# A change to a kernel

A Trainium2 kernel in Tile. Each change is traced through the code before it is run; then its result is given, and at the end why.

## The inputs

From the reference program:

~~~python
D_MODEL = 1024
BATCH = 1
SEQ = 1024
DEPTH = 1
MEM_LEN = 256
N_BRANCH = 4
BRANCH_WIDTH = D_MODEL // 4
RW_HEADS = 4
RW_HEAD_DIM = BRANCH_WIDTH // RW_HEADS
RW_DECAY_RANK = 64
RW_AAA_RANK = 64
RW_GATE_RANK = 160
RW_LN_EPS = 64e-5
RW_SHIFT_COLS = 3 * BRANCH_WIDTH + RW_DECAY_RANK + RW_AAA_RANK + RW_GATE_RANK
CONV_CH = BRANCH_WIDTH
CONV_WIDTH = 31
GLA_HEADS = 4
GLA_DK = BRANCH_WIDTH // 2 // GLA_HEADS
GLA_DV = BRANCH_WIDTH // GLA_HEADS
GLA_GATE_RANK = 16
GLA_TAU = 16.0
GLA_CHUNK = 64
GLA_EPS = 1e-5
FOX_HEADS = 4
FOX_HEAD_DIM = BRANCH_WIDTH // FOX_HEADS
FOX_BLOCK = 128
XA_HEADS = 4
XA_HEAD_DIM = D_MODEL // XA_HEADS
D_FF = ((8 * D_MODEL + 3 * 256 - 1) // (3 * 256)) * 256
ALPHA = (2.0 * DEPTH) ** 0.25
BETA = (8.0 * DEPTH) ** -0.25
LN_EPS = 1e-5
D_IN = sum(COL_SIZES)
kernel_name = "hybrid_rwkv7_conv_gla_fox_deepnorm"
_first_inputs = setup_inputs
_narrow_inputs = setup_inputs
~~~

The reference program's inputs, by name, type and shape:

~~~text
x: float32 [1, 1024, 1024]
mem: float32 [1, 256, 1024]
w_in: float32 [1, 1024, 7220]
rw_mu: float32 [1, 1056]
rw_w0: float32 [1, 256]
rw_w2: float32 [1, 64, 256]
rw_a0: float32 [1, 256]
rw_a2: float32 [1, 64, 256]
rw_g2: float32 [1, 160, 256]
rw_kk: float32 [1, 256]
rw_ka: float32 [1, 256]
rw_rk: float32 [1, 4, 64]
rw_ln_g: float32 [1, 256]
rw_ln_b: float32 [1, 256]
rw_up: float32 [1, 256, 1024]
cv_w: float32 [1, 31, 256]
cv_b: float32 [1, 256]
cv_ln_g: float32 [1, 256]
cv_ln_b: float32 [1, 256]
cv_up: float32 [1, 256, 1024]
gla_a2: float32 [1, 16, 128]
gla_ab: float32 [1, 128]
gla_ln_g: float32 [1, 256]
gla_up: float32 [1, 256, 1024]
fox_bf: float32 [1, 4]
fox_up: float32 [1, 256, 1024]
gate_b: float32 [1, 4, 1024]
w_out: float32 [1, 1024, 1024]
xa_wq: float32 [1, 1024, 1024]
xa_wk: float32 [1, 1024, 1024]
xa_wv: float32 [1, 1024, 1024]
xa_wo: float32 [1, 1024, 1024]
ffn_w1: float32 [1, 1024, 2816]
ffn_w3: float32 [1, 1024, 2816]
ffn_w2: float32 [1, 2816, 1024]
ln_g: float32 [1, 3, 1024]
ln_b: float32 [1, 3, 1024]
~~~

## The kernel

This version passes the check below. Parts that the changes do not touch are left out, as marked.

~~~python
import math
from contextlib import ExitStack
import numpy as np
import concourse.bass as bass
import concourse.tile as tile
from concourse import mybir
from concourse._compat import with_exitstack
F32 = mybir.dt.float32
F32R = mybir.dt.float32r
BF16 = mybir.dt.bfloat16
U32 = mybir.dt.uint32
AF = mybir.ActivationFunctionType
ALU = mybir.AluOpType
PSUM = bass.MemoryType.PSUM
DRAM = bass.MemoryType.DRAM
P = 128
T = 1024
D = 1024
KD = D // P
TH = 512
MEM = 256
NFF = 2816 // P
ALPHA = 2.0 ** 0.25
LN_EPS = 1e-5
RW_EPS = 64e-5
GLA_EPS = 1e-5
DSCALE = -math.exp(-0.5)
RW_BLOCKS = ["r0", "r1", "k0", "k1", "v0", "v1", "xwa", "xg", "misc"]
ST_BLOCKS = ["cb0", "ca0", "cb1", "ca1", "gq", "gk", "gv0", "gv1", "gr0", "gr1",
             "fq0", "fk0", "fv0", "fq1", "fk1", "fv1"]
BLOCKS = RW_BLOCKS + ST_BLOCKS
PC = {}
# ... lines 33 to 38 left out
NPC = _n
CC = {}
# ... lines 41 to 45 left out
NCC = _n
LEVELS = (16, 32)
def _consts():
    i = np.arange(P)
    s, t = i[:, None], i[None, :]
    c = np.zeros((P, NCC), np.float32)
    def put(name, a):
        c[:, CC[name]:CC[name] + a.shape[1]] = a
    put("ident", np.eye(P))
    put("bones", (s // 64 == t // 64) / 64.0)
    put("ones256", np.full((P, P), 1.0 / 256.0))
    put("ones1k", np.full((P, P), 1.0 / 1024.0))
    put("ce", DSCALE * np.concatenate([(s <= t) * 1.0 - (s <= 63), (s < t) * 1.0 - (s <= 63)], 1))
    same = s // 64 == t // 64
    put("gce", np.concatenate([same & (s <= t), same & (s > t)], 1) / 16.0)
    put("tri", (s <= t) * 1.0)
    put("id2", (s % 64 == np.arange(64)[None, :]) * 1.0)
    m = np.zeros((P, 3 * P), np.uint32)
    m[:, :P] = t > s
    m[:, P:2 * P] = t >= s
    m[:, 2 * P:] = same & (t >= s)
    lv = np.zeros((P, 4 * P), np.float32)
    for n, b in enumerate(LEVELS):
        lv[:, n * P:(n + 1) * P] = (s // (2 * b) == t // (2 * b)) & (s // b % 2 == 1) & (t // b % 2 == 0)
    lv[:, 2 * P:3 * P] = (t > s) * -1e38
    return c, m, lv
@with_exitstack
def hybrid_kernel(ctx, tc, io, out, dbg=None):
    nc = tc.nc
    dbg = dbg or {}
    mm = nc.tensor.matmul
    tt = nc.vector.tensor_tensor
    stt = nc.vector.scalar_tensor_tensor
    tsc = nc.vector.tensor_scalar
    act = nc.scalar.activation
    def dump(name, ap, sl=None):
        if name in dbg:
            o = dbg[name]
            nc.sync.dma_start(o if sl is None else o[sl], ap)
    cp = ctx.enter_context(tc.tile_pool(name="cp", bufs=1))
    wp = ctx.enter_context(tc.tile_pool(name="wp", bufs=2))
    pA = ctx.enter_context(tc.tile_pool(name="pA", bufs=16))
    pB = ctx.enter_context(tc.tile_pool(name="pB", bufs=9))
    pM = ctx.enter_context(tc.tile_pool(name="pM", bufs=8))
    stg = ctx.enter_context(tc.tile_pool(name="stg", bufs=3))
    dp = ctx.enter_context(tc.tile_pool(name="dp", bufs=1, space=DRAM))
    psg = ctx.enter_context(tc.tile_pool(name="psg", bufs=4, space=PSUM))
    cst = cp.tile([P, NCC], F32, tag="cst", name="cst")
    par = cp.tile([P, NPC], F32, tag="par", name="par")
    msk = cp.tile([P, 3 * P], U32, tag="msk", name="msk")
    lvl = cp.tile([P, 4 * P], BF16, tag="lvl", name="lvl")
    w2a = cp.tile([P, 256], F32, tag="w2a", name="w2a")
    lora = cp.tile([P, 256], F32, tag="lora", name="lora")
    g2a = cp.tile([P, 256], F32, tag="g2a", name="g2a")
    identb = cp.tile([P, P], BF16, tag="identb", name="identb")
    epsc = cp.tile([P, 2], F32, tag="epsc", name="epsc")
    def C(name, w=P):
        return cst[:, CC[name]:CC[name] + w]
    def pc(name, i=0):
        return par[:, PC[name] + i:PC[name] + i + 1]
    ident = C("ident")
    def load_consts():
# ... lines 108 to 114 left out
        lv = stg.tile([P, TH], F32, tag="stg", name="lvf")
# ... lines 116 to 118 left out
        nc.vector.memset(epsc[:, 0:1], LN_EPS)
        nc.vector.memset(epsc[:, 1:2], RW_EPS)
    def split(hi, lo, src):
        nc.scalar.copy(hi, src)
        tt(out=lo, in0=src, in1=hi.bitcast(F32), op=ALU.subtract)
    def weight(src, pool=wp, th="whi", tl="wlo"):
        raw = wp.tile([P, D], F32, tag="raw", name="wraw")
        nc.sync.dma_start(raw, src)
        hi = pool.tile([P, D], F32R, tag=th, name="whi")
        lo = pool.tile([P, D], F32R, tag=tl, name="wlo")
        split(hi, lo, raw)
        return hi, lo
    def mm3(ps, pairs, start=True, stop=True):
        n = len(pairs)
        for i, (lh, ll, rh, rl) in enumerate(pairs):
            mm(ps, lhsT=lh, rhs=rh, start=start and i == 0, stop=False)
        for i, (lh, ll, rh, rl) in enumerate(pairs):
            mm(ps, lhsT=ll, rhs=rh, start=False, stop=False)
            mm(ps, lhsT=lh, rhs=rl, start=False, stop=stop and i == n - 1)
    def rsqrt_newton(dst, v, pool, tag, eps=None):
        w = dst.shape
        ln = pool.tile(list(w), F32, tag=tag, name="rs_ln")
        if eps is None:
            act(ln, v, AF.Ln)
        else:
            act(ln, v, AF.Ln, bias=epsc[:, eps:eps + 1])
        act(dst, ln, AF.Exp, scale=-0.5)
        e = 0.0 if eps is None else (LN_EPS, RW_EPS)[eps]
        tt(out=ln, in0=dst, in1=dst, op=ALU.mult)
        stt(out=ln, in0=v, scalar=e, in1=ln, op0=ALU.add, op1=ALU.mult)
        tsc(out=ln, in0=ln, scalar1=-0.5, scalar2=1.5, op0=ALU.mult, op1=ALU.add)
        tt(out=dst, in0=dst, in1=ln, op=ALU.mult)
    def hs(hf):
        return slice(hf * TH, (hf + 1) * TH)
    w_first = weight(io["wblk"][0])
    nc.sync.dma_start(par, io["params"])
    xraw = [pM.tile([P, T], F32, tag="M", name="xraw") for _ in range(KD)]
    xh = [pA.tile([P, T], F32R, tag="A", name="xh") for _ in range(KD)]
    xl = [pA.tile([P, T], F32R, tag="A", name="xl") for _ in range(KD)]
    for hf in range(2):
# ... lines 159 to 162 left out
    def project(src, evac, w=None):
        wh, wl = w or weight(src)
        for hf in range(2):
            ps = psg.tile([P, TH], F32, tag="g", name="ps_g")
            mm3(ps, [(wh[:, k * P:(k + 1) * P], wl[:, k * P:(k + 1) * P],
                      xh[k][:, hs(hf)], xl[k][:, hs(hf)]) for k in range(KD)])
            evac(hf, ps)
    rkv = {n: [pB.tile([P, 2, TH], F32, tag="B", name=f"{n}{hf}") for hf in range(2)] for n in "rkv"}
    lo_in = {n: pB.tile([P, T], F32, tag="B", name=n) for n in ("xwa", "xg", "misc")}
    fz_d = dp.tile([4, T], F32, tag="fz_d", name="fz_d")
    gz_d = dp.tile([16, T], F32, tag="gz_d", name="gz_d")
    def shift_dst(n, hf):
        if n in lo_in:
            return lo_in[n][:, hs(hf)]
        return rkv[n[0]][hf][:, int(n[1]), :]
    for bi, n in enumerate(RW_BLOCKS):
        raw = pM.tile([P, T], F32, tag="M", name="praw")
# ... lines 180 to 182 left out
        tt(out=d0[:, 1:TH], in0=raw[:, 0:TH - 1], in1=raw[:, 1:TH], op=ALU.subtract)
        tt(out=d1, in0=raw[:, TH - 1:T - 1], in1=raw[:, TH:T], op=ALU.subtract)
# ... lines 185 to 190 left out
        for hf in range(2):
# ... lines 192 to 194 left out
    st_d = {n: dp.tile([P, T], F32, tag="st_" + n, name="st_" + n)
            for n in ("cu0", "cu1") + tuple(ST_BLOCKS[4:])}
    y_d = [dp.tile([2, P, T], F32, tag=f"y_d{b}", name=f"y_d{b}") for b in range(4)]
    def rwkv(t1, ps1):
        def ps(shape, name):
            return ps1.tile(shape, F32, tag="s", name=name)
        AT = [t1.tile([P, 4, P], F32, tag=f"AT{c}", name=f"AT{c}") for c in range(4)]
        sc = {n: t1.tile([P, 4, P], F32, tag=n, name=n) for n in ("ArbT", "AakT", "ArkT")}
        for t in AT + list(sc.values()):
            nc.gpsimd.memset(t, 0.0)
        GS = 16 * P + 16
        im_a = [dp.tile([32 * GS], F32, tag=f"im_a{c}", name=f"im_a{c}") for c in range(4)]
        im_x = [[dp.tile([32 * GS], F32, tag=f"im_x{c}{j}", name=f"im_x{c}{j}") for j in range(2)]
                for c in range(4)]
        def whole(d):
            return d.rearrange("(h x) -> h x", x=8 * GS)[:, 0:P * P].rearrange("h (s t) -> s h t", t=P)
        def diag(d):
            return d.rearrange("(g x) -> g x", x=GS)[:, 0:16 * P].rearrange(
                "g (s t) -> g s t", t=P)[:, :, 0:16]
# ... lines 214 to 219 left out
        def lvm(n):
            return lvl[:, n * P:(n + 1) * P].unsqueeze(1).broadcast_to([P, 4, P])
        def half(hf):
# ... lines 223 to 225 left out
            th = t1.tile([P, TH], F32, tag="th", name="th")
            act(th[0:64], xwa[0:64], AF.Tanh)
            nc.gpsimd.memset(th[64:65], 1.0)
            a = pM.tile([P, 2, TH], F32, tag="M", name="a")
# ... lines 230 to 233 left out
            kk = pM.tile([P, 2, TH], F32, tag="M", name="kk")
            sq = pM.tile([P, 2, TH], F32, tag="M", name="sq")
# ... lines 236 to 242 left out
            rs = pM.tile([P, 2, TH], F32, tag="M", name="rs")
            rsqrt_newton(rs, sq, pM, "M")
            tt(out=kk, in0=kk, in1=rs, op=ALU.mult)
            nb = pM.tile([P, 2, TH], F32, tag="M", name="nb")
            stt(out=nb, in0=kk, scalar=-1.0, in1=a, op0=ALU.mult, op1=ALU.mult)
            kmod = pM.tile([P, 2, TH], F32, tag="M", name="kmod")
# ... lines 249 to 252 left out
            rk = pM.tile([P, 2, TH], F32, tag="M", name="rk")
# ... lines 254 to 256 left out
            ecl = t1.tile([P, 4, 2], F32, tag="ecl", name="ecl", bufs=2)
            bm = t1.tile([P, 4, 2], F32, tag="bm", name="bm", bufs=2)
            G = pM.tile([P, 4, 256], F32, tag="M", name="G")
            for c in range(4):
# ... lines 261 to 263 left out
                sg = t1.tile([P, 256], F32, tag="sg", name="sg", bufs=2)
# ... lines 265 to 268 left out
                ee = t1.tile([P, 2, 256], F32, tag="ee", name="ee")
                act(ee, q, AF.Exp)
                en = t1.tile([P, 2, P], F32, tag="en", name="en")
# ... lines 272 to 296 left out
            y = pM.tile([P, 2, TH], F32, tag="M", name="y")
# ... lines 298 to 300 left out
        def chunk(hf, c, r, kk, nb, kmod, v, y, ecl, bm):
            cs = slice(c * P, (c + 1) * P)
            first = hf == 0 and c == 0
            X = t1.tile([P, 4, P], F32, tag="X", name="X")
            nc.sync.dma_start(X, whole(im_x[c][0]))
            XT = t1.tile([P, 4, P], F32, tag="XT", name="XT")
            nc.sync.dma_start(XT, whole(im_x[c][1]))
            S = None
            if not first:
                dd = t1.tile([P, 2], F32, tag="dd", name="dd")
                tt(out=dd, in0=bm[:, c], in1=st["ecl"], op=ALU.mult)
                S = t1.tile([P, 2, 64], F32, tag="S", name="S")
# ... lines 313 to 320 left out
            bk = t1.tile([P, 4, P], F32, tag="bk", name="bk")
# ... lines 322 to 326 left out
            vr = t1.tile([P, 2, P], F32, tag="vr", name="vr")
            nc.scalar.copy(vr, q[:, 0:2])
            PA = t1.tile([P, 4, P], F32, tag="PA", name="PA")
# ... lines 330 to 338 left out
            def vh(h):
                return vr[:, h % 2, 64 * (h // 2):64 * (h // 2) + 64]
# ... lines 341 to 344 left out
            A = AT[c]
            for n in range(2):
# ... lines 347 to 349 left out
                T1 = t1.tile([P, 4, P], F32, tag="T1", name="T1")
# ... lines 351 to 363 left out
            T1 = t1.tile([P, 4, 64], F32, tag="T1", name="T1")
# ... lines 365 to 372 left out
            UW = t1.tile([P, 4, P], F32, tag="UW", name="UW")
            nc.scalar.copy(UW, q)
            q = ps([P, 2, P], "ps_q")
# ... lines 376 to 378 left out
            QT = t1.tile([P, 2, P], F32, tag="QT", name="QT")
# ... lines 380 to 384 left out
            GT = t1.tile([P, 2, 64], F32, tag="GT", name="GT")
# ... lines 386 to 394 left out
            spre = t1.tile([P, 2, 64], F32, tag="spre", name="spre")
# ... lines 396 to 406 left out
        def finish(hf, rk, v, xg, misc, y):
            act(xg, xg, AF.Sigmoid)
            act(misc[0:32], misc[0:32], AF.Sigmoid)
            for p in range(2):
                q = ps([P, TH], "ps_mu")
                mm(q, lhsT=C("bones"), rhs=y[:, p], start=True, stop=True)
                tt(out=y[:, p], in0=y[:, p], in1=q, op=ALU.subtract)
            sq = pM.tile([P, 2, TH], F32, tag="M", name="ysq")
            act(sq, y, AF.Square)
            for p in range(2):
                q = ps([P, TH], "ps_var")
                mm(q, lhsT=C("bones"), rhs=sq[:, p], start=True, stop=True)
                rs = stg.tile([P, TH], F32, tag="stg", name="yrs")
                rsqrt_newton(rs, q, stg, "stg", eps=1)
                tt(out=y[:, p], in0=y[:, p], in1=rs, op=ALU.mult)
                nc.gpsimd.tensor_scalar(out=y[:, p], in0=y[:, p], scalar1=pc("rwg", p), scalar2=pc("rwb", p),
                                        op0=ALU.mult, op1=ALU.add)
            for p in range(2):
                q = ps([P, TH], "ps_bo")
                mm(q, lhsT=C("bones"), rhs=rk[:, p], start=True, stop=True)
                bo = stg.tile([P, TH], F32, tag="stg", name="bo")
                stt(out=bo, in0=q, scalar=64.0, in1=v[:, p], op0=ALU.mult, op1=ALU.mult)
                tt(out=y[:, p], in0=y[:, p], in1=bo, op=ALU.add)
                q = ps([P, TH], "ps_g2")
                mm(q, lhsT=g2a[:, p * P:(p + 1) * P], rhs=xg, start=True, stop=False)
                mm(q, lhsT=lora[0:32, p * P:(p + 1) * P], rhs=misc[0:32], start=False, stop=True)
                o = stg.tile([P, TH], F32, tag="stg", name="yo")
                tt(out=o, in0=y[:, p], in1=q, op=ALU.mult)
                nc.sync.dma_start(y_d[0][p, :, hs(hf)], o)
                dump("y_rw", o, (p, slice(None), hs(hf)))
        for hf in range(2):
            half(hf)
    def stage_projections(s2):
        sig = {}
        def evac(n):
            def f(hf, ps):
                t = s2.tile([P, TH], F32, tag="stg2", name="stg2")
                if n[:2] == "cb":
                    act(t, ps, AF.Sigmoid)
                    sig[hf] = t
                    return
                if n[:2] == "ca":
                    tt(out=t, in0=ps, in1=sig[hf], op=ALU.mult)
                    dst = st_d["cu" + n[2]]
                elif n[:2] == "fq":
                    act(t, ps, AF.Copy, scale=0.125)
                    dst = st_d[n]
                else:
                    nc.scalar.copy(t, ps)
                    dst = st_d[n]
                nc.sync.dma_start(dst[:, hs(hf)], t)
            return f
        for i, n in enumerate(ST_BLOCKS):
            project(io["wblk"][len(RW_BLOCKS) + i], evac(n))
    with ExitStack() as es:
        s2 = es.enter_context(tc.tile_pool(name="s2", bufs=4))
        t1 = es.enter_context(tc.tile_pool(name="t1", bufs=1))
        ps1 = es.enter_context(tc.tile_pool(name="ps1", bufs=4, space=PSUM))
        rwkv(t1, ps1)
        stage_projections(s2)
    def log_sigmoid(dst, x, tmp):
        act(tmp, x, AF.Abs)
        act(tmp, tmp, AF.Exp, scale=-1.0)
        act(tmp, tmp, AF.Ln, bias=1.0)
        stt(out=dst, in0=x, scalar=0.0, in1=tmp, op0=ALU.min, op1=ALU.subtract)
    def gla(t2, ps2):
        def ps(shape, name):
            return ps2.tile(shape, F32, tag="s", name=name)
        def load(n):
            t = pB.tile([P, T], F32, tag="B", name=n)
            nc.sync.dma_start(t, st_d[n])
            return t
        gz = pB.tile([P, T], F32, tag="B", name="gz")
        nc.gpsimd.memset(gz[32:64], 1.0)
        nc.sync.dma_start(gz[32:48], gz_d)
        def inputs(hf):
            ts = []
            for names in (("gq", "gk"), ("gv0", "gv1")):
                t = pB.tile([P, 2, TH], F32, tag="B", name="gin")
                for i, n in enumerate(names):
                    nc.sync.dma_start(t[:, i], st_d[n][:, hs(hf)])
                    ts.append(t[:, i])
            return ts
        first = inputs(0)
        la = pB.tile([P, 8, P], F32, tag="B", name="la")
        for g in range(2):
# ... lines 493 to 496 left out
            tmp = stg.tile([P, 4, P], F32, tag="stg", name="latmp")
            log_sigmoid(la[:, 4 * g:4 * g + 4], z, tmp)
        ke = pB.tile([P, T], F32, tag="B", name="ke")
        o = [pB.tile([P, T], F32, tag="B", name=f"go{b}") for b in range(2)]
        scm = []
        for _ in range(2):
            t = pB.tile([P, 2, 4, P], F32, tag="B", name="scm")
            nc.gpsimd.memset(t, 0.0)
            scm += [t[:, 0], t[:, 1]]
        ebl = t2.tile([P, 16], F32, tag="ebl", name="ebl", bufs=1)
        mbd = msk[:, 2 * P:].unsqueeze(1).broadcast_to([P, 4, P])
        S = None
        for hf in range(2):
            rows = []
            q, k, v0, v1 = first if hf == 0 else inputs(1)
            for i in range(4 * hf, 4 * hf + 4):
# ... lines 513 to 516 left out
                e = t2.tile([P, 3, P], F32, tag="ge", name="ge", bufs=2)
# ... lines 518 to 528 left out
                kv = t2.tile([P, 3, P], F32, tag="kv", name="kv", bufs=4)
# ... lines 530 to 546 left out
            zi = [ps2.tile([P, 8, 64], F32, tag="gi", name="ps_oe", bufs=2) for _ in range(2)]
            for i in range(4):
                for c in range(2):
# ... lines 550 to 563 left out
                    Sn = t2.tile([P, 256], F32, tag="gS", name="gS", bufs=2)
# ... lines 565 to 568 left out
                    S = Sn
# ... lines 570 to 572 left out
        for b in range(2):
            sr = load(f"gr{b}")
            act(sr, sr, AF.Silu)
            for hf in range(2):
                ob = o[b][:, hs(hf)]
                sq = stg.tile([P, TH], F32, tag="stg", name="gsq")
# ... lines 579 to 581 left out
                rs = stg.tile([P, TH], F32, tag="stg", name="grs")
# ... lines 583 to 587 left out
    def fox_decay(t2, ps2):
        c_d = dp.tile([2, 4, T], F32, tag="c_d", name="c_d")
        fz = pB.tile([4, T], F32, tag="B", name="fz")
        nc.sync.dma_start(fz, fz_d)
        tsc(out=fz, in0=fz, scalar1=par[0:4, PC["foxb"]:PC["foxb"] + 1], scalar2=None, op0=ALU.add)
        tmp = pB.tile([4, T], F32, tag="B", name="fztmp")
        log_sigmoid(fz, fz, tmp)
        z = ps2.tile([P, 8, 4], F32, tag="s", name="ps_lf")
        for i in range(8):
            nc.tensor.transpose(z[:, i], fz[:, i * P:(i + 1) * P], ident[0:4, 0:4])
        lf = t2.tile([P, 8, 4], F32, tag="lf", name="lf", bufs=1)
        nc.vector.tensor_copy(lf, z)
        for g in range(2):
            z = ps2.tile([4, 4, P], F32, tag="s", name="ps_c")
# ... lines 602 to 614 left out
    def fox(t2, ps2, c_d):
        for p in range(2):
            qa, ka = [], []
            for u in range(2):
                h = 2 * p + u
                for n, lst, row in (("fq", qa, 64), ("fk", ka, 65)):
                    t = t2.tile([66, T], F32, tag="T", name=n)
# ... lines 622 to 625 left out
            vt = pB.tile([P, T], F32, tag="B", name="fvt")
            nc.sync.dma_start(vt, st_d[f"fv{p}"])
            vr = pB.tile([P, 8, P], F32, tag="B", name="fvr")
            for g in range(2):
                z = ps2.tile([P, 4, P], F32, tag="s", name="ps_fv")
# ... lines 631 to 633 left out
            for g in range(2):
                zo = ps2.tile([P, 4, P], F32, tag="gi", name="ps_fo", bufs=2)
# ... lines 636 to 638 left out
                o = stg.tile([P, TH], F32, tag="stg", name="fo")
# ... lines 640 to 642 left out
    def head(p, u, i, qa, ka, vr, zo, t2, ps2):
# ... lines 644 to 647 left out
        for b in range(0, n, TH):
            z = ps2.tile([P, TH], F32, tag="s", name="ps_fs")
# ... lines 650 to 655 left out
        st = t2.tile([P, 8], F32, tag="fst", name="fst", bufs=4)
# ... lines 657 to 661 left out
        pr = pB.tile([P, T], F32, tag="B", name="fp")
# ... lines 663 to 668 left out
        pt = pB.tile([P, 8, P], F32, tag="B", name="fpt")
        for j0 in range(0, i + 1, 4):
            m = min(4, i + 1 - j0)
            z = ps2.tile([P, 4, P], F32, tag="s", name="ps_ft")
# ... lines 673 to 677 left out
    def conv(ps2):
        ys = []
        for b in range(2):
            u = pB.tile([P, T], F32, tag="B", name="cu")
            nc.sync.dma_start(u, st_d[f"cu{b}"])
            y = pB.tile([P, T], F32, tag="B", name="cy")
            def w(j):
                return pc("cvw", 2 * j + b)
# ... lines 686 to 690 left out
        for hf in range(2):
            z = ps2.tile([P, TH], F32, tag="s", name="ps_cm")
# ... lines 693 to 695 left out
            for b in range(2):
                tt(out=ys[b][:, hs(hf)], in0=ys[b][:, hs(hf)], in1=z, op=ALU.subtract)
                t = stg.tile([P, TH], F32, tag="stg", name="csq")
                act(t, ys[b][:, hs(hf)], AF.Square)
                sq.append(t)
            z = ps2.tile([P, TH], F32, tag="s", name="ps_cv")
            for b in range(2):
                mm(z, lhsT=C("ones256"), rhs=sq[b], start=b == 0, stop=b == 1)
            rs = stg.tile([P, TH], F32, tag="stg", name="crs")
# ... lines 705 to 712 left out
    def gates(br, t2):
        yh, yl = [], []
        for k in range(2):
            h = t2.tile([P, T], F32R, tag="yh", name="yh", bufs=2)
            l = t2.tile([P, T], F32R, tag="yl", name="yl", bufs=2)
            for hf in range(2):
                t = t2.tile([P, TH], F32, tag="yld", name="yld")
# ... lines 720 to 723 left out
        for j in range(KD):
            raw = t2.tile([P, 256], F32, tag="uraw", name="uraw")
            nc.sync.dma_start(raw, io["ups"][br, j])
            uh = t2.tile([P, 256], F32R, tag="uh", name="uh")
            ul = t2.tile([P, 256], F32R, tag="ul", name="ul")
# ... lines 729 to 731 left out
            if br == 0:
                merged.append(pM.tile([P, T], F32, tag="M", name="merged"))
            for hf in range(2):
                ps = psg.tile([P, TH], F32, tag="g", name="ps_gate")
                mm3(ps, [(gh[:, k * P:(k + 1) * P], gl[:, k * P:(k + 1) * P],
                          xh[k][:, hs(hf)], xl[k][:, hs(hf)]) for k in range(KD)])
                pu = psg.tile([P, TH], F32, tag="g", name="ps_up")
                c = [slice(k * P, (k + 1) * P) for k in range(2)]
                mm3(pu, [(uh[:, c[k]], ul[:, c[k]], yh[k][:, hs(hf)], yl[k][:, hs(hf)]) for k in range(2)])
                sg = t2.tile([P, TH], F32, tag="sg", name="gsig", bufs=2)
# ... lines 742 to 748 left out
    with ExitStack() as es:
        ty = es.enter_context(tc.tile_pool(name="ty", bufs=2))
        ps2 = es.enter_context(tc.tile_pool(name="ps2", bufs=2, space=PSUM))
        conv(ps2)
        with tc.tile_pool(name="t2", bufs=1) as t2:
            gla(t2, ps2)
        with tc.tile_pool(name="t3", bufs=4) as t3:
# ... lines 756 to 763 left out
    t4 = ctx.enter_context(tc.tile_pool(name="t4", bufs=10))
    ps4 = ctx.enter_context(tc.tile_pool(name="ps4", bufs=4, space=PSUM))
    class HL:
        def __init__(self, pool, tag, name):
            self.h, self.l = [], []
            for lst in (self.h, self.l):
                for _ in range(KD // 2):
                    t = pool.tile([P, 2, TH], F32R, tag=tag, name=name)
                    lst += [t[:, 0], t[:, 1]]
    def proj_pairs(wh, wl, hl):
        return [(wh[:, k * P:(k + 1) * P], wl[:, k * P:(k + 1) * P], hl.h[k], hl.l[k]) for k in range(KD)]
    def gps(name):
        return psg.tile([P, TH], F32, tag="g", name=name)
    def sps(shape, name):
        return ps4.tile(shape, F32, tag="s", name=name)
    class Norm:
        def __init__(self, hf, tiles, idx, on_pe=False):
            self.ap = [t[:, hs(hf)] for t in tiles]
            self.idx, self.on_pe = idx, on_pe
            if on_pe:
                self.q = sps([P, TH], "ps_mean")
            else:
                self.s = t4.tile([P, TH], F32, tag="lns", name="lns", bufs=1)
        def add(self, j):
            ap = self.ap
            if self.on_pe:
                mm(self.q, lhsT=C("ones1k"), rhs=ap[j], start=j == 0, stop=j == KD - 1)
            elif j == 1:
                tt(out=self.s, in0=ap[0], in1=ap[1], op=ALU.add)
            elif j > 1:
                tt(out=self.s, in0=self.s, in1=ap[j], op=ALU.add)
        def finish(self, sink, affine_act=False):
            ap, idx = self.ap, self.idx
            if self.on_pe:
                q = self.q
            else:
                q = sps([P, TH], "ps_mean")
                mm(q, lhsT=C("ones1k"), rhs=self.s, start=True, stop=True)
            acc, v = None, sps([P, TH], "ps_var")
            for j in range(KD):
                tt(out=ap[j], in0=ap[j], in1=q, op=ALU.subtract)
                t = stg.tile([P, TH], F32, tag="stg", name="lnq")
                act(t, ap[j], AF.Square)
                if self.on_pe:
                    mm(v, lhsT=C("ones1k"), rhs=t, start=j == 0, stop=j == KD - 1)
                elif acc is None:
                    acc = t
                else:
                    tt(out=acc, in0=acc, in1=t, op=ALU.add)
            if not self.on_pe:
                mm(v, lhsT=C("ones1k"), rhs=acc, start=True, stop=True)
            rs = stg.tile([P, TH], F32, tag="stg", name="lnr")
            rsqrt_newton(rs, v, stg, "stg", eps=0)
            for j in range(KD):
                g, b = pc("lng", 8 * idx + j), pc("lnb", 8 * idx + j)
                tt(out=ap[j], in0=ap[j], in1=rs, op=ALU.mult)
                if affine_act and j % 2 == 0:
                    act(ap[j], ap[j], AF.Identity, scale=g, bias=b)
                else:
                    nc.gpsimd.tensor_scalar(out=ap[j], in0=ap[j], scalar1=g, scalar2=b,
                                            op0=ALU.mult, op1=ALU.add)
                sink(j, ap[j])
    def residual(dst, src, ps):
        xr = t4.tile([P, TH], F32, tag="xr", name="xr", bufs=2)
        nc.sync.dma_start(xr, src)
        stt(out=dst, in0=xr, scalar=ALPHA, in1=ps, op0=ALU.mult, op1=ALU.add)
    mh = [HL(pB, "B", "mA"), HL(t4, "T", "mB")]
    for hf in range(2):
        for j in range(KD):
            split(mh[hf].h[j], mh[hf].l[j], merged[j][:, hs(hf)])
    x1 = [pM.tile([P, T], F32, tag="M", name="x1") for _ in range(KD)]
    x1_d = dp.tile([KD, P, T], F32, tag="x1_d", name="x1_d")
    xq = [HL(pB, "B", "x1A"), HL(t4, "T", "x1B")]
    def sink1(hf):
        def f(j, ap):
            nc.sync.dma_start(x1_d[j, :, hs(hf)], ap)
            dump("x1", ap, (j, slice(None), hs(hf)))
            split(xq[hf].h[j], xq[hf].l[j], ap)
        return f
    w_o = []
    for hf in range(2):
        ln = Norm(hf, x1, 0)
# ... lines 846 to 848 left out
            ps = gps("ps_wo")
# ... lines 850 to 852 left out
        ln.finish(sink1(hf))
    mth, mtl = [], []
    for g in range(2):
        raw = pA.tile([P, 4, MEM], F32, tag="A", name="mraw")
        for k in range(4):
            nc.sync.dma_start(raw[:, k], io["memT"][4 * g + k])
        h = pA.tile([P, 4, MEM], F32R, tag="A", name="memh")
        l = pA.tile([P, 4, MEM], F32R, tag="A", name="meml")
        split(h, l, raw)
# ... lines 862 to 864 left out
    for j in range(KD):
        if j % 4 == 0:
            th_, tl_ = (pA.tile([P, 4, MEM], F32R, tag="A", name=n) for n in ("kTh", "kTl"))
            kh += [th_[:, i] for i in range(4)]
            kl += [tl_[:, i] for i in range(4)]
        wh, wl = weight(io["xa_wk"][j])
        ps = gps("ps_k")[:, 0:MEM]
        mm3(ps, [(wh[:, k * P:(k + 1) * P], wl[:, k * P:(k + 1) * P], mth[k], mtl[k]) for k in range(KD)])
        split(kh[j], kl[j], ps)
    vhi = [pA.tile([P, D], F32R, tag="A", name="vh") for _ in range(2)]
    vlo = [pA.tile([P, D], F32R, tag="A", name="vl") for _ in range(2)]
    pv = [[gps("ps_v") for _ in range(2)] for _ in range(2)]
    for k in range(KD):
        wh, wl = weight(io["xa_wv"][k])
# ... lines 879 to 884 left out
    for m in range(2):
        for n in range(2):
            split(vhi[m][:, hs(n)], vlo[m][:, hs(n)], pv[m][n])
    qh = [HL(pA, "A", "qA"), HL(pM, "M", "qB")]
    def attend(hf, h):
        pt = [sps([P, 4, P], "ps_pt") for _ in range(2)]
        for i in range(4):
            ps = sps([P, MEM], "ps_xs")
            ts_ = slice(i * P, (i + 1) * P)
            mm3(ps, [(qh[hf].h[j][:, ts_], qh[hf].l[j][:, ts_], kh[j], kl[j]) for j in (2 * h, 2 * h + 1)])
            st = t4.tile([P, 4], F32, tag="xst", name="xst", bufs=4)
            nc.vector.tensor_reduce(out=st[:, 0:1], in_=ps, op=ALU.max, axis=mybir.AxisListType.X)
            tsc(out=st[:, 0:1], in0=st[:, 0:1], scalar1=-0.0625, scalar2=None, op0=ALU.mult)
            pr = t4.tile([P, MEM], F32, tag="xp", name="xp", bufs=2)
            act(pr, ps, AF.Exp, scale=0.0625, bias=st[:, 0:1], accum_out=st[:, 1:2])
            nc.vector.reciprocal(st[:, 2:3], st[:, 1:2])
            tsc(out=pr, in0=pr, scalar1=st[:, 2:3], scalar2=None, op0=ALU.mult)
            for m in range(2):
                nc.tensor.transpose(pt[m][:, i], pr[:, m * P:(m + 1) * P], ident)
        pth = t4.tile([P, 2, TH], F32R, tag="T", name="pth")
        ptl = t4.tile([P, 2, TH], F32R, tag="T", name="ptl")
        for m in range(2):
            split(pth[:, m], ptl[:, m], pt[m].rearrange("p a b -> p (a b)"))
        for d in range(2):
            ps = sps([P, TH], "ps_xo")
            cs = slice((2 * h + d) * P, (2 * h + d + 1) * P)
            mm3(ps, [(vhi[m][:, cs], vlo[m][:, cs], pth[:, m], ptl[:, m]) for m in range(2)])
            split(qh[hf].h[2 * h + d], qh[hf].l[2 * h + d], ps)
    for j in range(KD):
        wh, wl = weight(io["xa_wq"][j])
        for hf in range(2):
            ps = gps("ps_q")
            mm3(ps, proj_pairs(wh, wl, xq[hf]))
            split(qh[hf].h[j], qh[hf].l[j], ps)
        for hf, h in {3: [(0, 0)], 5: [(0, 1), (1, 0)], 7: [(0, 2), (1, 1)]}.get(j, []):
            attend(hf, h)
    for hf, h in ((0, 3), (1, 2), (1, 3)):
        attend(hf, h)
    x2 = [pB.tile([P, T], F32, tag="B", name="x2") for _ in range(KD)]
    xf = [HL(t4, "T", "x2A"), HL(pA, "A", "x2B")]
    def sink2(hf):
        def f(j, ap):
            dump("x2", ap, (j, slice(None), hs(hf)))
            split(xf[hf].h[j], xf[hf].l[j], ap)
            nc.gpsimd.tensor_scalar(out=ap, in0=ap, scalar1=ALPHA, scalar2=0.0, op0=ALU.mult, op1=ALU.add)
        return f
    for hf in range(2):
        ln = Norm(hf, x2, 1)
        for j in range(KD):
            ps = gps("ps_wo")
            mm3(ps, proj_pairs(*weight(io["xa_wo"][j]), qh[hf]))
            residual(x2[j][:, hs(hf)], x1_d[j, :, hs(hf)], ps)
            ln.add(j)
        ln.finish(sink2(hf))
    hid = {}
    def ffn_up(f, halves):
        if f not in hid:
            hid[f] = tuple(pM.tile([P, T], F32R, tag="M", name=n) for n in ("hh", "hl"))
        hh, hl = hid[f]
        w1 = weight(io["ffn_w1"][f])
        w3 = weight(io["ffn_w3"][f])
        for hf in halves:
            p1, p3 = gps("ps_w1"), gps("ps_w3")
            mm3(p1, proj_pairs(*w1, xf[hf]))
            mm3(p3, proj_pairs(*w3, xf[hf]))
            s = stg.tile([P, TH], F32, tag="stg", name="hs")
            act(s, p1, AF.Silu)
            tt(out=s, in0=s, in1=p3, op=ALU.mult)
            split(hh[:, hs(hf)], hl[:, hs(hf)], s)
    def ffn_down(f, halves, ln=None, w=None):
        hh, hl = hid[f]
        wh, wl = w or weight(io["ffn_w2"][f])
        for j in range(KD):
            cs = slice(j * P, (j + 1) * P)
            for hf in halves:
                ps = sps([P, TH], "ps_w2")
                mm3(ps, [(wh[:, cs], wl[:, cs], hh[:, hs(hf)], hl[:, hs(hf)])])
                tt(out=x2[j][:, hs(hf)], in0=x2[j][:, hs(hf)], in1=ps, op=ALU.add)
            if ln is not None:
                ln.add(j)
    LEAD, TAIL = 3, 4
    for hf in range(2):
        for f in range(LEAD):
            ffn_up(f, (hf,))
    for f in range(LEAD - 1):
        ffn_down(f, (0, 1))
    for f in range(LEAD, NFF):
        ffn_up(f, (0, 1))
        if f - 1 < NFF - TAIL:
            ffn_down(f - 1, (0, 1))
    def sink3(hf):
        def f(j, ap):
            nc.sync.dma_start(out[j, :, hs(hf)], ap)
        return f
    w_t = {f: weight(io["ffn_w2"][f], pA, "A", "A") for f in range(NFF - TAIL, NFF)}
    for hf in range(2):
        ln = Norm(hf, x2, 2, on_pe=hf == 1)
        for f in range(NFF - TAIL, NFF):
            ffn_down(f, (hf,), ln if f == NFF - 1 else None, w_t[f])
        ln.finish(sink3(hf), affine_act=hf == 1)
def _pack(inp):
# ... lines 986 to 995 left out
    def cols(name, i=0, width=P):
        return w[:, off[name] + i:off[name] + i + width]
# ... lines 998 to 1012 left out
    def tiles(m):
        K, F = m.shape
        return m.reshape(K // P, P, F // P, P).transpose(2, 1, 0, 3).reshape(F // P, P, K)
# ... lines 1016 to 1025 left out
    def put(name, a):
        a = a.reshape(-1, P).T
        prm[:, PC[name]:PC[name] + a.shape[1]] = a
# ... lines 1029 to 1045 left out
def _build(arrays, dbg_shapes=None):
    import concourse.bacc as bacc
    nc = bacc.Bacc("TRN2", target_bir_lowering=False, num_devices=1, dynamic_dma_scratch_size=2048)
    io = {n: nc.dram_tensor(n, a.shape, mybir.dt.from_np(a.dtype), kind="ExternalInput").ap()
          for n, a in arrays.items()}
    out = nc.dram_tensor("outT", (KD, P, T), F32, kind="ExternalOutput").ap()
    dbg = {n: nc.dram_tensor(n, s, F32, kind="ExternalOutput").ap() for n, s in (dbg_shapes or {}).items()}
    with tile.TileContext(nc) as tc:
        hybrid_kernel(tc, io, out, dbg)
    return nc
def kernel(**inputs):
    from concourse.bass_utils import run_bass_kernel_spmd
    arrays = _pack(inputs)
    nc = _build(arrays)
    r = run_bass_kernel_spmd(nc, [arrays], core_ids=[0])
    o = r.results[0]["outT"]
    return np.ascontiguousarray(o.reshape(D, T).T)[None]
~~~

## The check

Each version is built for the chip and then run in the instruction-level simulator with its race detector on. The run must end, and the outputs must be finite and agree with the reference within bounds. A version can fail by a data race, a semaphore race, a deadlock, NaN or inf, wrong values, a read of memory that it has not written, or a refusal by the build. The simulator fills memory that was never written with NaN and refuses most reads of bytes that still belong to an earlier tile. Tile gives a tile its slot at its first write; tiles of one tag take their slots in the order in which the code first writes them, while other ready work may be reordered; a deadlock over slots is found when the kernel is built.

## Change 1, to the kernel above

~~~diff
--- before.py
+++ after.py
@@ -118,15 +118,15 @@
         nc.vector.tensor_copy(identb, ident)
         nc.vector.memset(epsc[:, 0:1], LN_EPS)
         nc.vector.memset(epsc[:, 1:2], RW_EPS)
-    def split(hi, lo, src):
+    def split(hi, lo, src, eng=nc.vector):
         nc.scalar.copy(hi, src)
-        tt(out=lo, in0=src, in1=hi.bitcast(F32), op=ALU.subtract)
-    def weight(src, pool=wp, th="whi", tl="wlo"):
+        eng.tensor_tensor(out=lo, in0=src, in1=hi.bitcast(F32), op=ALU.subtract)
+    def weight(src, pool=wp, th="whi", tl="wlo", eng=nc.vector):
         raw = wp.tile([P, D], F32, tag="raw", name="wraw")
         nc.sync.dma_start(raw, src)
         hi = pool.tile([P, D], F32R, tag=th, name="whi")
         lo = pool.tile([P, D], F32R, tag=tl, name="wlo")
-        split(hi, lo, raw)
+        split(hi, lo, raw, eng)
         return hi, lo
     def mm3(ps, pairs, start=True, stop=True):
         n = len(pairs)
@@ -134,7 +134,8 @@
             mm(ps, lhsT=lh, rhs=rh, start=start and i == 0, stop=False)
         for i, (lh, ll, rh, rl) in enumerate(pairs):
             mm(ps, lhsT=ll, rhs=rh, start=False, stop=False)
-            mm(ps, lhsT=lh, rhs=rl, start=False, stop=stop and i == n - 1)
+            ins = mm(ps, lhsT=lh, rhs=rl, start=False, stop=stop and i == n - 1)
+        return ins
     def rsqrt_newton(dst, v, pool, tag, eps=None):
         w = dst.shape
         ln = pool.tile(list(w), F32, tag=tag, name="rs_ln")
@@ -772,18 +773,24 @@
                     lst += [t[:, 0], t[:, 1]]
     def proj_pairs(wh, wl, hl):
         return [(wh[:, k * P:(k + 1) * P], wl[:, k * P:(k + 1) * P], hl.h[k], hl.l[k]) for k in range(KD)]
-    def gps(name):
-        return psg.tile([P, TH], F32, tag="g", name=name)
-    def sps(shape, name):
-        return ps4.tile(shape, F32, tag="s", name=name)
+    def gps(name, shape=(P, TH)):
+        return psg.tile(list(shape), F32, tag="g", name=name)
+    def sps(name, shape=(P, TH)):
+        return ps4.tile(list(shape), F32, tag="s", name=name)
+    def drain(gen, n=None):
+        while n is None or n > 0:
+            if next(gen, gen) is gen:
+                return
+            n = n if n is None else n - 1
     class Norm:
-        def __init__(self, hf, tiles, idx, on_pe=False):
-            self.ap = [t[:, hs(hf)] for t in tiles]
-            self.idx, self.on_pe = idx, on_pe
+        def __init__(self, tiles, sl, idx, alloc, on_pe=False):
+            self.ap = [t[:, sl] for t in tiles]
+            self.w = sl.stop - sl.start
+            self.idx, self.alloc, self.on_pe = idx, alloc, on_pe
             if on_pe:
-                self.q = sps([P, TH], "ps_mean")
+                self.q = alloc("ps_mean")[:, 0:self.w]
             else:
-                self.s = t4.tile([P, TH], F32, tag="lns", name="lns", bufs=1)
+                self.s = t4.tile([P, TH], F32, tag="lns", name="lns", bufs=1)[:, 0:self.w]
         def add(self, j):
             ap = self.ap
             if self.on_pe:
@@ -792,17 +799,17 @@
                 tt(out=self.s, in0=ap[0], in1=ap[1], op=ALU.add)
             elif j > 1:
                 tt(out=self.s, in0=self.s, in1=ap[j], op=ALU.add)
-        def finish(self, sink, affine_act=False):
-            ap, idx = self.ap, self.idx
+        def steps(self, sink, affine_act=False):
+            ap, idx, w = self.ap, self.idx, self.w
             if self.on_pe:
                 q = self.q
             else:
-                q = sps([P, TH], "ps_mean")
+                q = self.alloc("ps_mean")[:, 0:w]
                 mm(q, lhsT=C("ones1k"), rhs=self.s, start=True, stop=True)
-            acc, v = None, sps([P, TH], "ps_var")
+            acc, v = None, self.alloc("ps_var")[:, 0:w]
             for j in range(KD):
                 tt(out=ap[j], in0=ap[j], in1=q, op=ALU.subtract)
-                t = stg.tile([P, TH], F32, tag="stg", name="lnq")
+                t = stg.tile([P, TH], F32, tag="stg", name="lnq")[:, 0:w]
                 act(t, ap[j], AF.Square)
                 if self.on_pe:
                     mm(v, lhsT=C("ones1k"), rhs=t, start=j == 0, stop=j == KD - 1)
@@ -810,10 +817,12 @@
                     acc = t
                 else:
                     tt(out=acc, in0=acc, in1=t, op=ALU.add)
+                yield
             if not self.on_pe:
                 mm(v, lhsT=C("ones1k"), rhs=acc, start=True, stop=True)
-            rs = stg.tile([P, TH], F32, tag="stg", name="lnr")
+            rs = stg.tile([P, TH], F32, tag="stg", name="lnr")[:, 0:w]
             rsqrt_newton(rs, v, stg, "stg", eps=0)
+            yield
             for j in range(KD):
                 g, b = pc("lng", 8 * idx + j), pc("lnb", 8 * idx + j)
                 tt(out=ap[j], in0=ap[j], in1=rs, op=ALU.mult)
@@ -823,6 +832,7 @@
                     nc.gpsimd.tensor_scalar(out=ap[j], in0=ap[j], scalar1=g, scalar2=b,
                                             op0=ALU.mult, op1=ALU.add)
                 sink(j, ap[j])
+                yield
     def residual(dst, src, ps):
         xr = t4.tile([P, TH], F32, tag="xr", name="xr", bufs=2)
         nc.sync.dma_start(xr, src)
@@ -841,8 +851,9 @@
             split(xq[hf].h[j], xq[hf].l[j], ap)
         return f
     w_o = []
+    side = iter(())
     for hf in range(2):
-        ln = Norm(hf, x1, 0)
+        ln = Norm(x1, hs(hf), 0, sps)
         for j in range(KD):
             if hf == 0:
                 w_o.append(weight(io["w_out"][j], pA, "A", "A"))
@@ -850,7 +861,9 @@
             mm3(ps, proj_pairs(*w_o[j], mh[hf]))
             residual(x1[j][:, hs(hf)], io["xT"][j, :, hs(hf)], ps)
             ln.add(j)
-        ln.finish(sink1(hf))
+            drain(side, 3)
+        drain(side)
+        side = ln.steps(sink1(hf))
     mth, mtl = [], []
     for g in range(2):
         raw = pA.tile([P, 4, MEM], F32, tag="A", name="mraw")
@@ -858,7 +871,7 @@
             nc.sync.dma_start(raw[:, k], io["memT"][4 * g + k])
         h = pA.tile([P, 4, MEM], F32R, tag="A", name="memh")
         l = pA.tile([P, 4, MEM], F32R, tag="A", name="meml")
-        split(h, l, raw)
+        split(h, l, raw, nc.gpsimd)
         mth += [h[:, k] for k in range(4)]
         mtl += [l[:, k] for k in range(4)]
     kh, kl = [], []
@@ -867,29 +880,31 @@
             th_, tl_ = (pA.tile([P, 4, MEM], F32R, tag="A", name=n) for n in ("kTh", "kTl"))
             kh += [th_[:, i] for i in range(4)]
             kl += [tl_[:, i] for i in range(4)]
-        wh, wl = weight(io["xa_wk"][j])
+        wh, wl = weight(io["xa_wk"][j], eng=nc.gpsimd)
         ps = gps("ps_k")[:, 0:MEM]
         mm3(ps, [(wh[:, k * P:(k + 1) * P], wl[:, k * P:(k + 1) * P], mth[k], mtl[k]) for k in range(KD)])
         split(kh[j], kl[j], ps)
+        drain(side, 1)
     vhi = [pA.tile([P, D], F32R, tag="A", name="vh") for _ in range(2)]
     vlo = [pA.tile([P, D], F32R, tag="A", name="vl") for _ in range(2)]
     pv = [[gps("ps_v") for _ in range(2)] for _ in range(2)]
     for k in range(KD):
-        wh, wl = weight(io["xa_wv"][k])
+        wh, wl = weight(io["xa_wv"][k], eng=nc.gpsimd)
         for m in range(2):
             ms = slice(m * P, (m + 1) * P)
             for n in range(2):
                 for i, (a, b) in enumerate(((mth, wh), (mtl, wh), (mth, wl))):
                     mm(pv[m][n], lhsT=a[k][:, ms], rhs=b[:, hs(n)], start=k == 0 and i == 0,
                        stop=k == KD - 1 and i == 2)
+        drain(side, 2)
     for m in range(2):
         for n in range(2):
             split(vhi[m][:, hs(n)], vlo[m][:, hs(n)], pv[m][n])
+    drain(side)
     qh = [HL(pA, "A", "qA"), HL(pM, "M", "qB")]
     def attend(hf, h):
-        pt = [sps([P, 4, P], "ps_pt") for _ in range(2)]
-        for i in range(4):
-            ps = sps([P, MEM], "ps_xs")
+        def scores(i):
+            ps = sps("ps_xs", (P, MEM))
             ts_ = slice(i * P, (i + 1) * P)
             mm3(ps, [(qh[hf].h[j][:, ts_], qh[hf].l[j][:, ts_], kh[j], kl[j]) for j in (2 * h, 2 * h + 1)])
             st = t4.tile([P, 4], F32, tag="xst", name="xst", bufs=4)
@@ -899,28 +914,83 @@
             act(pr, ps, AF.Exp, scale=0.0625, bias=st[:, 0:1], accum_out=st[:, 1:2])
             nc.vector.reciprocal(st[:, 2:3], st[:, 1:2])
             tsc(out=pr, in0=pr, scalar1=st[:, 2:3], scalar2=None, op0=ALU.mult)
-            for m in range(2):
-                nc.tensor.transpose(pt[m][:, i], pr[:, m * P:(m + 1) * P], ident)
+            return pr
+        pt = [sps("ps_pt", (P, 4, P)) for _ in range(2)]
+        prs = [scores(0), scores(1)]
+        for i in range(4):
+            ins = yield
+            with tc.issue_after(ins):
+                for m in range(2):
+                    nc.tensor.transpose(pt[m][:, i], prs[i][:, m * P:(m + 1) * P], ident)
+                if i < 2:
+                    prs.append(scores(i + 2))
         pth = t4.tile([P, 2, TH], F32R, tag="T", name="pth")
         ptl = t4.tile([P, 2, TH], F32R, tag="T", name="ptl")
         for m in range(2):
             split(pth[:, m], ptl[:, m], pt[m].rearrange("p a b -> p (a b)"))
-        for d in range(2):
-            ps = sps([P, TH], "ps_xo")
-            cs = slice((2 * h + d) * P, (2 * h + d + 1) * P)
-            mm3(ps, [(vhi[m][:, cs], vlo[m][:, cs], pth[:, m], ptl[:, m]) for m in range(2)])
-            split(qh[hf].h[2 * h + d], qh[hf].l[2 * h + d], ps)
-    for j in range(KD):
-        wh, wl = weight(io["xa_wq"][j])
-        for hf in range(2):
-            ps = gps("ps_q")
-            mm3(ps, proj_pairs(wh, wl, xq[hf]))
-            split(qh[hf].h[j], qh[hf].l[j], ps)
-        for hf, h in {3: [(0, 0)], 5: [(0, 1), (1, 0)], 7: [(0, 2), (1, 1)]}.get(j, []):
-            attend(hf, h)
-    for hf, h in ((0, 3), (1, 2), (1, 3)):
-        attend(hf, h)
+        ins = yield
+        with tc.issue_after(ins):
+            for d in range(2):
+                ps = sps("ps_xo")
+                cs = slice((2 * h + d) * P, (2 * h + d + 1) * P)
+                mm3(ps, [(vhi[m][:, cs], vlo[m][:, cs], pth[:, m], ptl[:, m]) for m in range(2)])
+                split(qh[hf].h[2 * h + d], qh[hf].l[2 * h + d], ps)
+    def gemm(j, hf, w, hl, evac):
+        ps = gps("ps_q")
+        pairs = proj_pairs(*w, hl)
+        yield mm3(ps, pairs[0:4], True, False)
+        ins = mm3(ps, pairs[4:8], False, True)
+        evac(ps)
+        yield ins
+    def queries():
+        for j in range(KD):
+            w = weight(io["xa_wq"][j])
+            for hf in range(2):
+                yield from gemm(j, hf, w, xq[hf], lambda ps: split(qh[hf].h[j], qh[hf].l[j], ps))
     x2 = [pB.tile([P, T], F32, tag="B", name="x2") for _ in range(KD)]
+    ln2 = []
+    def outputs(hf):
+        ln2.append(Norm(x2, hs(hf), 1, sps))
+        for j in range(KD):
+            w = weight(io["xa_wo"][j])
+            yield from gemm(j, hf, w, qh[hf],
+                            lambda ps: residual(x2[j][:, hs(hf)], x1_d[j, :, hs(hf)], ps))
+            ln2[hf].add(j)
+    last = [None]
+    def fill(gen, n):
+        for _ in range(n):
+            ins = next(gen, None)
+            if ins is None:
+                return
+            last[0] = ins
+    def run(units, gen, n):
+        units = [attend(*u) for u in units]
+        for u in units:
+            next(u)
+        while units:
+            fill(gen, n)
+            left = []
+            for u in units:
+                try:
+                    u.send(last[0].ins)
+                    left.append(u)
+                except StopIteration:
+                    pass
+            units = left
+    qg = queries()
+    fill(qg, 8)
+    run([(0, 0)], qg, 1)
+    fill(qg, 3)
+    run([(0, 1)], qg, 1)
+    run([(1, 0)], qg, 1)
+    fill(qg, 1)
+    run([(0, 2)], qg, 1)
+    fill(qg, 32)
+    run([(0, 3), (1, 1)], iter(()), 0)
+    og = outputs(0)
+    run([(1, 2)], og, 1)
+    run([(1, 3)], og, 1)
+    fill(og, 16)
     xf = [HL(t4, "T", "x2A"), HL(pA, "A", "x2B")]
     def sink2(hf):
         def f(j, ap):
@@ -928,60 +998,68 @@
             split(xf[hf].h[j], xf[hf].l[j], ap)
             nc.gpsimd.tensor_scalar(out=ap, in0=ap, scalar1=ALPHA, scalar2=0.0, op0=ALU.mult, op1=ALU.add)
         return f
-    for hf in range(2):
-        ln = Norm(hf, x2, 1)
-        for j in range(KD):
-            ps = gps("ps_wo")
-            mm3(ps, proj_pairs(*weight(io["xa_wo"][j]), qh[hf]))
-            residual(x2[j][:, hs(hf)], x1_d[j, :, hs(hf)], ps)
-            ln.add(j)
-        ln.finish(sink2(hf))
+    side = ln2[0].steps(sink2(0))
+    og = outputs(1)
+    for _ in range(8):
+        fill(og, 2)
+        drain(side, 3)
+    fill(og, 1)
+    drain(side)
     hid = {}
-    def ffn_up(f, halves):
+    def ffn_up(f, halves, eng=nc.vector):
         if f not in hid:
             hid[f] = tuple(pM.tile([P, T], F32R, tag="M", name=n) for n in ("hh", "hl"))
         hh, hl = hid[f]
-        w1 = weight(io["ffn_w1"][f])
-        w3 = weight(io["ffn_w3"][f])
+        w1 = weight(io["ffn_w1"][f], eng=eng)
+        w3 = weight(io["ffn_w3"][f], eng=eng)
         for hf in halves:
             p1, p3 = gps("ps_w1"), gps("ps_w3")
             mm3(p1, proj_pairs(*w1, xf[hf]))
             mm3(p3, proj_pairs(*w3, xf[hf]))
-            s = stg.tile([P, TH], F32, tag="stg", name="hs")
+            s = t4.tile([P, TH], F32, tag="xr", name="hs", bufs=2)
             act(s, p1, AF.Silu)
             tt(out=s, in0=s, in1=p3, op=ALU.mult)
             split(hh[:, hs(hf)], hl[:, hs(hf)], s)
-    def ffn_down(f, halves, ln=None, w=None):
-        hh, hl = hid[f]
-        wh, wl = w or weight(io["ffn_w2"][f])
+    def ffn_down(fs, ws, sls, ln=None):
         for j in range(KD):
             cs = slice(j * P, (j + 1) * P)
-            for hf in halves:
-                ps = sps([P, TH], "ps_w2")
-                mm3(ps, [(wh[:, cs], wl[:, cs], hh[:, hs(hf)], hl[:, hs(hf)])])
-                tt(out=x2[j][:, hs(hf)], in0=x2[j][:, hs(hf)], in1=ps, op=ALU.add)
+            for sl in sls:
+                ps = sps("ps_w2")[:, 0:sl.stop - sl.start]
+                mm3(ps, [(wh[:, cs], wl[:, cs], hid[f][0][:, sl], hid[f][1][:, sl])
+                         for f, (wh, wl) in zip(fs, ws)])
+                tt(out=x2[j][:, sl], in0=x2[j][:, sl], in1=ps, op=ALU.add)
             if ln is not None:
                 ln.add(j)
+            yield
     LEAD, TAIL = 3, 4
-    for hf in range(2):
-        for f in range(LEAD):
-            ffn_up(f, (hf,))
+    halves = (hs(0), hs(1))
+    side = ln2[1].steps(sink2(1))
+    for f in range(LEAD):
+        ffn_up(f, (0,), nc.gpsimd)
+        drain(side, 8)
+    drain(side)
+    for f in range(LEAD):
+        ffn_up(f, (1,))
     for f in range(LEAD - 1):
-        ffn_down(f, (0, 1))
+        drain(ffn_down((f,), (weight(io["ffn_w2"][f]),), halves))
     for f in range(LEAD, NFF):
         ffn_up(f, (0, 1))
         if f - 1 < NFF - TAIL:
-            ffn_down(f - 1, (0, 1))
-    def sink3(hf):
+            drain(ffn_down((f - 1,), (weight(io["ffn_w2"][f - 1]),), halves))
+    def sink3(sl):
         def f(j, ap):
-            nc.sync.dma_start(out[j, :, hs(hf)], ap)
+            nc.sync.dma_start(out[j, :, sl], ap)
         return f
-    w_t = {f: weight(io["ffn_w2"][f], pA, "A", "A") for f in range(NFF - TAIL, NFF)}
-    for hf in range(2):
-        ln = Norm(hf, x2, 2, on_pe=hf == 1)
-        for f in range(NFF - TAIL, NFF):
-            ffn_down(f, (hf,), ln if f == NFF - 1 else None, w_t[f])
-        ln.finish(sink3(hf), affine_act=hf == 1)
+    fs = range(NFF - TAIL, NFF)
+    ws = [weight(io["ffn_w2"][f], pA, "A", "A") for f in fs]
+    side = iter(())
+    for n, sl in enumerate((slice(0, 512), slice(512, 768), slice(768, 1024))):
+        ln = Norm(x2, sl, 2, gps, on_pe=n == 2)
+        for _ in ffn_down(fs, ws, (sl,), ln):
+            drain(side, 3)
+        drain(side)
+        side = ln.steps(sink3(sl), affine_act=n == 2)
+    drain(side)
 def _pack(inp):
     f = {k: np.asarray(v) for k, v in inp.items()}
     w = f["w_in"][0]
@@ -1043,6 +1121,7 @@
     o["glaw"] = np.concatenate([f["gla_a2"][0], f["gla_ab"]], 0)
     o["consts"], o["masks"], o["levels"] = _consts()
     return {k: np.ascontiguousarray(v) for k, v in o.items()}
+TCKW = {}
 def _build(arrays, dbg_shapes=None):
     import concourse.bacc as bacc
     nc = bacc.Bacc("TRN2", target_bir_lowering=False, num_devices=1, dynamic_dma_scratch_size=2048)
@@ -1050,7 +1129,7 @@
           for n, a in arrays.items()}
     out = nc.dram_tensor("outT", (KD, P, T), F32, kind="ExternalOutput").ap()
     dbg = {n: nc.dram_tensor(n, s, F32, kind="ExternalOutput").ap() for n, s in (dbg_shapes or {}).items()}
-    with tile.TileContext(nc) as tc:
+    with tile.TileContext(nc, **TCKW) as tc:
         hybrid_kernel(tc, io, out, dbg)
     return nc
 def kernel(**inputs):
~~~

### Trace

1. The hunks, in order.
   - `split` and `weight` take an engine. `mm3` returns its last matmul. `gps` and `sps` take name, then shape. `drain` is new.
   - `Norm` takes a column slice and an allocator. `finish` becomes the generator `steps`, with tags "lns", "stg", "s" and "g".
   - The first norm's steps are spread over w_out, keys and values. Some lo parts move to GpSimd.
   - `attend` becomes a generator: two scores ahead, transposes under `tc.issue_after`, then the output. Its tags are "s" (PSUM), "xp", "xst" and "T".
   - `gemm`, `queries`, `outputs`, `fill` and `run` schedule it. One call runs two heads together.
   - The FFN silu scratch moves from "stg" to "xr". `ffn_down` accumulates over several f. The last norm has slices of 512, 256 and 256. `TCKW` is an empty dict.

2. Is the GpSimd subtraction legal? It runs in `split(h, l, raw, nc.gpsimd)` and in `weight(..., eng=nc.gpsimd)`, where raw, hi and lo all lie in SBUF. `split(kh[j], kl[j], ps)` reads PSUM but keeps the default vector engine. The Trainium skill's PSUM page bars GpSimd from PSUM only, so no operand breaks it.

3. Does splitting the accumulation in `gemm` break a group? `mm3(ps, pairs[0:4], True, False)` starts it and stops nothing; `mm3(ps, pairs[4:8], False, True)` continues the same ps. Only other banks are touched between them. With one f or four, `ffn_down` starts once per ps. The has_written rule holds.

4. Does "lns" with bufs=1 lock or get overwritten? The new Norm first writes `self.s` at `add(1)`. After j=0, `drain(side, 3)` has already issued the old `mm(q, ..., rhs=self.s)`. For `outputs(1)`, `fill(og, 2)` covers j=0 and suspends before `add(0)`; the drain then issues the old read. The read comes first in code each time.

5. Are all generators exhausted? Queries have 8·2·2 = 32 yields. `fill(qg, 8)` completes j=0,1. An attend has five sends, so the run of (0,0) adds 5 (13) and `fill(qg, 3)` reaches 16, j=0..3, for (0,1). The runs of (0,1) and (1,0) bring 26, one more 27, enough for head 2 (24 completes j=0..5). The run of (0,2) ends at 32, and `fill(qg, 32)` ends the generator. `evac(ps)` is called before the final yield, so its lambda sees the current j and hf. `outputs(0)` has 16 yields, against 5+5+16 requests, so `ln2[0].add(7)` runs. `outputs(1)` gets 16 plus 1. Nothing is left undone.

6. Do the norm steps fit in "stg" and PSUM? acc holds one of three "stg" slots and a lnq another; later rs and rs_ln take two. `hs` in the FFN has moved to "xr", so it does not interleave there. Next to the x1 norm the GEMMs use `gps` and the norm `sps`; in the tail these are reversed, and mean, var and the next mean fit four "g" slots.

7. A single `attend`, by slots of "s". `ps4` has bufs=4, and each tile takes one bank. The `pt` tiles are created first but first written by the transposes, so the order of first writes is xs0, xs1, pt0, pt1, xs2, xs3, xo0, xo1. After the first transposes two slots hold pt, and two remain for scores. For "xp" (bufs=2), pr0 and pr1 fill it and pr2 takes pr0's slot after the transposes of i=0. A single head proceeds.

8. Two heads together: `run([(0, 3), (1, 1)], iter(()), 0)`. Call them A and B. `fill(gen, 0)` does nothing, and `last[0]` is still the last query matmul, so the send has a value. First writes of "s" in code order:
   - next(A): xsA0, xsA1. next(B): xsB0, xsB1.
   - send 1 to A: ptA0, ptA1, xsA2. send 1 to B: ptB0, ptB1, xsB2.
   - send 2 to A: transposes i=1, xsA3. send 2 to B: transposes i=1, xsB3.

9. Can xsB2 get a slot? Before it, ptA0, ptA1, ptB0 and ptB1 must all have been written: four tiles in four slots. A's pt tiles are released after `split(pth[:, m], ptl[:, m], pt[m]...)`, which follows the transposes of i=3. Those read `prs[3]`, made from xsA3. By the order of first writes xsA3 comes after xsB2. B's pt tiles also wait for their i=3, which needs xsB3, later still. So xsB2 waits for a pt release, that release waits for xsA3 or xsB3, and these wait for xsB2. Could reordering of other ready work break this? Transposes of i=1 may move forward, but they free no "s" slot. The cycle closes.

10. "xp" makes it tighter. Code order is prA0, prA1, prB0, prB1, prA2, with two slots. prA2 needs prB0's release, so both of B's i=0 transposes, into ptB0 and ptB1. Slots then hold ptA0, ptA1, xsA2 and ptB0; ptB1 needs xsA2's release, which needs prA2's Exp. This is a second cycle, reached even before xsB2.

11. "T" has ten slots. The x1B tiles (eight) can be released once the queries have finished, so pth and ptl of both heads find room. No cycle is added there.

12. The remaining places: the merged `ffn_down` reads hid tiles f=18..21, eight "M" tiles in eight slots, as before. Its weights take eight "A" slots beside the eight of x2B. The lines left out (load_consts, chunk, gates and others) carry only unchanged calls to `split` and `weight` where visible, and play no part in the finding.

13. Weighing: the GpSimd moves, accumulation groups and generator counts hold. The paired heads need five PSUM tiles from a four-slot tag, with the releases behind the blocked tile, on every schedule. The scheduler should find the cycle during the build, before any instruction runs. The forecast is a deadlock over slots.

Verdict before the run: it deadlocks (chance of passing: 4 in 100).

### Result

The version deadlocked.

~~~text
DeadlockException: Deadlock detected!
Tile xr_10320 (needed by I-10321, InstDMACopy from kernel.py::838) is waiting for a slot of tag 'xr' (without tag= or offset=, a tile's tag is its name) of pool 't4' (bufs=2); all of that tag's slots are held by xr_10177, xr_10229.
Tile whi_10243 (needed by I-10245, InstTensorCopy from kernel.py::122) is waiting for a slot of tag 'whi' (without tag= or offset=, a tile's tag is its name) of pool 'wp' (bufs=2); all of that tag's slots are held by whi_10132, whi_10198.
Tile wraw_10393 (needed by I-10394, InstDMACopy from kernel.py::126) is waiting for a slot of tag 'raw' of pool 'wp' (bufs=2); all of that tag's slots are held by wraw_10241, wraw_10340.
Tile ps_pt_9950 (needed by I-9996, InstMatmult from kernel.py::924) is waiting for a slot of tag 's' of pool 'ps4' (bufs=4); all of that tag's slots are held by ps_pt_9919, ps_pt_9920, ps_pt_9949, ps_xs_9981.
Tile xp_9991 (needed by I-9992, InstActivation from kernel.py::914) is waiting for a slot of tag 'xp' (without tag= or offset=, a tile's tag is its name) of pool 't4' (bufs=2); all of that tag's slots are held by xp_9961, xp_9975.
If the tiles on a line above must be live at the same time, raise bufs= for their tag or give some of them another tag.
  line 1138, in kernel: nc = _build(arrays)
  line 1132, in _build: with tile.TileContext(nc, **TCKW) as tc:
~~~

## Trying a fix

Step 10 found it. In `run([(0, 3), (1, 1)], iter(()), 0)`, `xp_9991` is prA2, blocked by prB0 and prB1 (`xp_9961`, `xp_9975`); `ps_pt_9950` is ptB1, blocked by ptA0, ptA1, ptB0 and xsA2 (`ps_xs_9981`). A repair must place one head's pt outside "s"; idle "g" keeps the pairing.

~~~diff
--- before.py
+++ after.py
@@ -903,5 +903,5 @@
     drain(side)
     qh = [HL(pA, "A", "qA"), HL(pM, "M", "qB")]
-    def attend(hf, h):
+    def attend(hf, h, alloc=sps):
         def scores(i):
             ps = sps("ps_xs", (P, MEM))
@@ -916,5 +916,5 @@
             tsc(out=pr, in0=pr, scalar1=st[:, 2:3], scalar2=None, op0=ALU.mult)
             return pr
-        pt = [sps("ps_pt", (P, 4, P)) for _ in range(2)]
+        pt = [alloc("ps_pt", (P, 4, P)) for _ in range(2)]
         prs = [scores(0), scores(1)]
         for i in range(4):
@@ -987,5 +987,5 @@
     run([(0, 2)], qg, 1)
     fill(qg, 32)
-    run([(0, 3), (1, 1)], iter(()), 0)
+    run([(0, 3), (1, 1, gps)], iter(()), 0)
     og = outputs(0)
     run([(1, 2)], og, 1)
~~~

Head B's pt takes two of four "g" slots, free once the last queries are evacuated; "s" keeps ptA0, ptA1 and two slots for scores. B's transposes of i=0 then release prB0, so prA2 proceeds, and prB2, prA3 and prB3 follow in two "xp" slots. `outputs(0)` keeps two "g" slots. No memory is added. The main risk is a later fault that the build had not reached, in the last norms or their "stg" scratch; it looks small. Chance of passing: 86 in 100.

The patched version passed the check.

The run confirms the cure in the check; the patched version was not run on a chip. The pairing of (0, 3) with (1, 1) stays, and no explicit order is added. While head B's `pt` lives, `outputs(0)` has two "g" slots instead of four. "A repair must place one head's pt outside "s"" is too strong: running the two heads one after the other would break both cycles too. No other printed `run` call pairs heads.

## Why change 1 failed

The deciding rule is given with the check: tiles of one tag get their slots in code order of first write, and other ready work may be reordered without changing that order. A release that needs the waiting tile, or a tile behind it in its tag, therefore cannot come unless another slot of the tag is released first. Before the change `attend` ran whole, one head at a time, so only one pair of `pt` tiles stood in "s" while scores were made.

On a chip. The build stops while the instructions are being ordered, so no program exists and nothing reaches a chip.

The trace in hindsight. The forecast was right. Step 10 decided it: the build stopped at the pair of waits that it names. Step 9's cycle over xsB2 is a sound argument on tag "s" alone, but the build stopped earlier, at ptB1. In the patched version B's `pt` tiles stand in "g", so neither cycle exists although the two heads still run together. Its pass also supports the closed doubts on the GpSimd subtraction, "lns", "stg" and the merged `ffn_down`, whose lines the patch leaves alone. Step 12 set the left-out lines aside, and the finding did not need them.

To carry over. When a change interleaves two generators that share pool tags, list the first writes of each tag in code order across both. Then check, for each tile that must wait, that a slot of its tag can be released without that tile or a later one of the tag, following links through the other tags such as "xp".
